# Layer 1 of the fused decoder trunk: expert ordering, first-round expert choice, expert weight prefetch and first dispatch block

A Trainium2 kernel in raw Bass, reviewed for correctness before it was run.

## The reference

~~~python
import jax, jax.numpy as jnp
from jax import lax
import numpy as np
D_MODEL = 1024
BATCH = 1
SEQ = 256
DEPTH = 2
D_MIX = D_MODEL
POOL_WIDTH = D_MIX // 4
POOL_WINDOWS = (2, 4, 8, 16)
POOL_GROUP = POOL_WIDTH // len(POOL_WINDOWS)
QK_NOPE = 128
QK_ROPE = 64
V_HEAD = 128
ATTN_WIDTH = D_MIX - POOL_WIDTH
N_HEADS = ATTN_WIDTH // V_HEAD
Q_LORA = 384
KV_LORA = 256
IN_WIDTH = POOL_WIDTH + Q_LORA + KV_LORA + QK_ROPE
ROPE_THETA = 10000.0
Q_BLOCK = 128
N_EXPERTS = 64
TOP_K = 8
N_GROUPS = 8
TOPK_GROUPS = 4
D_EXPERT = D_MODEL // 4
ROUTED_SCALE = 2.5
DISPATCH_BLOCK = 256
DEEPNORM_ALPHA = (2.0 * DEPTH) ** 0.25
DEEPNORM_BETA = (8.0 * DEPTH) ** -0.25
LN_EPS = 1e-5
RMS_EPS = 1e-6
kernel_name = "hybrid_pool_mla_moe_deepnorm_adaln"
def layer_norm(x, g, b):
    xf = x.astype(jnp.float32)
    mu = xf.mean(-1, keepdims=True)
    var = jnp.square(xf - mu).mean(-1, keepdims=True)
    return ((xf - mu) * lax.rsqrt(var + LN_EPS) * g.astype(jnp.float32) + b.astype(jnp.float32)).astype(x.dtype)
def rms_norm(x, g):
    xf = x.astype(jnp.float32)
    return (xf * lax.rsqrt(jnp.mean(xf * xf, -1, keepdims=True) + RMS_EPS) * g.astype(jnp.float32)).astype(x.dtype)
def apply_rope(x, positions):
    half = QK_ROPE // 2
    inv_freq = ROPE_THETA ** (-jnp.arange(half, dtype=jnp.float32) / half)
    ang = positions.astype(jnp.float32)[..., None] * inv_freq
    cos, sin = jnp.cos(ang), jnp.sin(ang)
    if x.ndim == 4:
        cos, sin = cos[:, :, None, :], sin[:, :, None, :]
    xf = x.astype(jnp.float32)
    x1, x2 = xf[..., :half], xf[..., half:]
    return jnp.concatenate([x1 * cos - x2 * sin, x2 * cos + x1 * sin], axis=-1).astype(x.dtype)
def causal_pool_mixer(u, w_pool, pool_scale):
    S = u.shape[1]
    uf = u.astype(jnp.float32)
    t = jnp.arange(S)
    outs = []
    for gi, w in enumerate(POOL_WINDOWS):
        ug = uf[..., gi * POOL_GROUP:(gi + 1) * POOL_GROUP]
        cs = jnp.cumsum(ug, axis=1)
        lagged = jnp.pad(cs, ((0, 0), (w, 0), (0, 0)))[:, :S]
        count = jnp.minimum(t + 1, w).astype(jnp.float32)[None, :, None]
        token_mix = (cs - lagged) / count - ug
        outs.append(jnp.einsum('bsc,cd->bsd', token_mix.astype(u.dtype), w_pool[gi]))
    return jnp.concatenate(outs, axis=-1) * pool_scale
def mla_mixer(q_lat, kv_lat, k_rope, positions, q_norm_g, kv_norm_g, w_uq, w_ukv):
    B, S, _ = q_lat.shape
    q = (rms_norm(q_lat, q_norm_g) @ w_uq).reshape(B, S, N_HEADS, QK_NOPE + QK_ROPE)
    q_nope, q_rope = q[..., :QK_NOPE], apply_rope(q[..., QK_NOPE:], positions)
    kv = (rms_norm(kv_lat, kv_norm_g) @ w_ukv).reshape(B, S, N_HEADS, QK_NOPE + V_HEAD)
    k_nope, v = kv[..., :QK_NOPE], kv[..., QK_NOPE:]
    k_rope = apply_rope(k_rope, positions)
    scale = (QK_NOPE + QK_ROPE) ** -0.5
    outs = []
    for i in range(S // Q_BLOCK):
        q0, q1 = i * Q_BLOCK, (i + 1) * Q_BLOCK
        s = (jnp.einsum('bqhd,bkhd->bhqk', q_nope[:, q0:q1], k_nope[:, :q1])
             + jnp.einsum('bqhr,bkr->bhqk', q_rope[:, q0:q1], k_rope[:, :q1])).astype(jnp.float32) * scale
        causal = jnp.arange(q0, q1)[:, None] >= jnp.arange(q1)[None, :]
        p = jax.nn.softmax(jnp.where(causal, s, -jnp.inf), axis=-1).astype(v.dtype)
        outs.append(jnp.einsum('bhqk,bkhd->bqhd', p, v[:, :q1]))
    return jnp.concatenate(outs, axis=1).reshape(B, S, ATTN_WIDTH)
def swiglu(x, w_gate, w_up, w_down):
    return (jax.nn.silu(x @ w_gate) * (x @ w_up)) @ w_down
def route(ht, w_router, router_bias):
    T = ht.shape[0]
    scores = jax.nn.sigmoid(ht.astype(jnp.float32) @ w_router.astype(jnp.float32))
    choice = (scores + router_bias.astype(jnp.float32)).reshape(T, N_GROUPS, N_EXPERTS // N_GROUPS)
    group_score = lax.top_k(choice, 2)[0].sum(-1)
    _, top_groups = lax.top_k(group_score, TOPK_GROUPS)
    group_mask = jax.nn.one_hot(top_groups, N_GROUPS, dtype=jnp.float32).sum(1) > 0
    masked = jnp.where(group_mask[:, :, None], choice, -jnp.inf).reshape(T, N_EXPERTS)
    _, idx = lax.top_k(masked, TOP_K)
    w = jnp.take_along_axis(scores, idx, axis=-1)
    w = w / w.sum(-1, keepdims=True) * ROUTED_SCALE
    return idx, w
def routed_moe(h, w_router, router_bias, w_gate, w_up, w_down):
    B, S, D = h.shape
    T = B * S
    ht = h.reshape(T, D)
    idx, gates = route(ht, w_router, router_bias)
    A = T * TOP_K
    flat_e = idx.reshape(A)
    flat_tok = (jnp.arange(A) // TOP_K).astype(jnp.int32)
    flat_g = gates.reshape(A)
    order = jnp.argsort(flat_e)
    e_sorted = flat_e[order]
    counts = jnp.bincount(flat_e, length=N_EXPERTS)
    start = jnp.cumsum(counts) - counts
    padded = (counts + DISPATCH_BLOCK - 1) // DISPATCH_BLOCK * DISPATCH_BLOCK
    pad_end = jnp.cumsum(padded)
    pad_start = pad_end - padded
    dest = pad_start[e_sorted] + (jnp.arange(A) - start[e_sorted])
    P = (-(-A // DISPATCH_BLOCK) + N_EXPERTS) * DISPATCH_BLOCK
    NB = P // DISPATCH_BLOCK
    buf_tok = jnp.zeros((P,), jnp.int32).at[dest].set(flat_tok[order])
    buf_gate = jnp.zeros((P,), jnp.float32).at[dest].set(flat_g[order])
    blk_expert = jnp.minimum(jnp.searchsorted(pad_end, jnp.arange(NB) * DISPATCH_BLOCK, side='right'),
                             N_EXPERTS - 1)
    def expert_block(acc, xs):
        e, tok, g = xs
        y = swiglu(ht[tok], w_gate[e], w_up[e], w_down[e])
        return acc.at[tok].add(g[:, None] * y.astype(jnp.float32)), None
    acc, _ = lax.scan(expert_block, jnp.zeros((T, D), jnp.float32),
                      (blk_expert, buf_tok.reshape(NB, DISPATCH_BLOCK), buf_gate.reshape(NB, DISPATCH_BLOCK)))
    return acc.astype(h.dtype).reshape(B, S, D)
def setup_inputs(seed: int = 0) -> dict:
    key = jax.random.key(seed)
    ks = jax.random.split(key, 26)
    L, D, E, F = DEPTH, D_MODEL, N_EXPERTS, D_EXPERT
    def nrm(k, shape, scale):
        return jax.random.normal(k, shape, jnp.float32) * scale
    return {
        "x": nrm(ks[0], (BATCH, SEQ, D), 1.0),
        "c": nrm(ks[1], (BATCH, D), 1.0),
        "positions": (jnp.arange(SEQ, dtype=jnp.int32)[None, :]
                      + jax.random.randint(ks[2], (BATCH, 1), 0, 4096, dtype=jnp.int32)),
        "w_ada": nrm(ks[3], (L, D, 6 * D), D ** -0.5),
        "b_ada": nrm(ks[4], (L, 6 * D), 0.01),
        "w_in": nrm(ks[5], (L, D, IN_WIDTH), D ** -0.5),
        "q_norm_g": 1.0 + nrm(ks[6], (L, Q_LORA), 0.01),
        "kv_norm_g": 1.0 + nrm(ks[7], (L, KV_LORA), 0.01),
        "w_uq": nrm(ks[8], (L, Q_LORA, N_HEADS * (QK_NOPE + QK_ROPE)), Q_LORA ** -0.5),
        "w_ukv": nrm(ks[9], (L, KV_LORA, N_HEADS * (QK_NOPE + V_HEAD)), KV_LORA ** -0.5),
        "w_pool": nrm(ks[10], (L, len(POOL_WINDOWS), POOL_GROUP, POOL_GROUP), POOL_GROUP ** -0.5),
        "pool_scale": 1.0 + nrm(ks[11], (L, POOL_WIDTH), 0.1),
        "w_out": nrm(ks[12], (L, D_MIX, D), DEEPNORM_BETA * D_MIX ** -0.5),
        "ln1_g": 1.0 + nrm(ks[13], (L, D), 0.01),
        "ln1_b": nrm(ks[14], (L, D), 0.01),
        "w_router": nrm(ks[15], (L, D, E), D ** -0.5),
        "router_bias": nrm(ks[16], (L, E), 0.01),
        "w_exp_gate": nrm(ks[17], (L, E, D, F), D ** -0.5),
        "w_exp_up": nrm(ks[18], (L, E, D, F), D ** -0.5),
        "w_exp_down": nrm(ks[19], (L, E, F, D), DEEPNORM_BETA * F ** -0.5),
        "w_sh_gate": nrm(ks[20], (L, D, F), D ** -0.5),
        "w_sh_up": nrm(ks[21], (L, D, F), D ** -0.5),
        "w_sh_down": nrm(ks[22], (L, F, D), DEEPNORM_BETA * F ** -0.5),
        "ln2_g": 1.0 + nrm(ks[23], (L, D), 0.01),
        "ln2_b": nrm(ks[24], (L, D), 0.01),
    }
def reference(x, c, positions, w_ada, b_ada, w_in, q_norm_g, kv_norm_g, w_uq, w_ukv, w_pool, pool_scale,
              w_out, ln1_g, ln1_b, w_router, router_bias, w_exp_gate, w_exp_up, w_exp_down,
              w_sh_gate, w_sh_up, w_sh_down, ln2_g, ln2_b):
    cond = jax.nn.silu(c)
    split_cols = [POOL_WIDTH, POOL_WIDTH + Q_LORA, POOL_WIDTH + Q_LORA + KV_LORA]
    for l in range(DEPTH):
        mod = (cond @ w_ada[l] + b_ada[l])[:, None, :]
        sh1, sc1, g1, sh2, sc2, g2 = jnp.split(mod, 6, axis=-1)
        h = x * (1.0 + sc1) + sh1
        u, q_lat, kv_lat, k_rope = jnp.split(h @ w_in[l], split_cols, axis=-1)
        pooled = causal_pool_mixer(u, w_pool[l], pool_scale[l])
        attn = mla_mixer(q_lat, kv_lat, k_rope, positions, q_norm_g[l], kv_norm_g[l], w_uq[l], w_ukv[l])
        mixed = jnp.concatenate([pooled, attn], axis=-1) @ w_out[l]
        x = layer_norm(DEEPNORM_ALPHA * x + g1 * mixed, ln1_g[l], ln1_b[l])
        h = x * (1.0 + sc2) + sh2
        ffn = (swiglu(h, w_sh_gate[l], w_sh_up[l], w_sh_down[l])
               + routed_moe(h, w_router[l], router_bias[l], w_exp_gate[l], w_exp_up[l], w_exp_down[l]))
        x = layer_norm(DEEPNORM_ALPHA * x + g2 * ffn, ln2_g[l], ln2_b[l])
    return x
_drawn_inputs = setup_inputs
def setup_inputs(seed=0):
    import zlib
    import numpy as np
    out = dict(_drawn_inputs(seed))
    spreads = {}
    factors = {'q_norm_g': 7.072, 'kv_norm_g': 4.11}
    for name, (base, spread) in spreads.items():
        noise = np.random.default_rng([zlib.crc32(name.encode()), seed]).standard_normal(out[name].shape)
        drawn = base * np.exp(spread * noise) if base else spread * noise
        out[name] = __import__('jax').numpy.asarray(drawn.astype(out[name].dtype))
    for name, factor in factors.items():
        out[name] = (out[name] * factor).astype(out[name].dtype)
    return out
~~~

## The kernel before

This version passed the check below.

Parts that the change does not touch are left out, as marked.

~~~python
from contextlib import ExitStack
import numpy as np
import concourse.bass as bass
from concourse import mybir
P = 128
F32 = mybir.dt.float32
F32R = mybir.dt.float32r
I32 = mybir.dt.int32
ALU = mybir.AluOpType
ACT = mybir.ActivationFunctionType
AX_X = mybir.AxisListType.X
NT = 2
T = NT * P
D = 1024
KT = D // P
L = 2
assert L == 2
WINDOWS = (2, 4, 8, 16)
POOL = 256
QL, KVL, ROPE, NOPE, VH = 384, 256, 64, 128, 128
HALF = ROPE // 2
H = 6
INW = POOL + QL + KVL + ROPE
HW = INW // 2
QW = NOPE + ROPE
E, NG, TOPG, TOPK = 64, 8, 4, 8
F = 256
FT = F // P
PAIR_UNIT = P // 2
QUAD_UNIT = P // 4
RING = 4
SLOTS = 6
HEAD = 2
FORCED = (4, 2)
CYCLES = 10
CYCLE = 6
NROUNDS = HEAD + 2 * CYCLES
assert 2 * HEAD + CYCLES * CYCLE == E
PAIR_RANKS = ((0, 2, 16, 4, 14, 6, 8, 10, 18, 12, 20, 22), (0, 18, 16, 4, 10, 6, 8, 14, 2, 12, 20, 22))
QUAD_RANKS = ((44, 56, 60, 40, 32, 52, 48, 24, 28, 36), (28, 56, 60, 40, 32, 52, 48, 44, 24, 36))
ALPHA = (2.0 * L) ** 0.25
LN_EPS, RMS_EPS = 1e-5, 1e-6
ROUTED = 2.5
SCALE = float(QW) ** -0.5
NEG = -1e30
ADA_W = 2048
ADA_BUFS = 4
ADA_JOBS = ((None, 0, 8), (None, 24, 32))
NEXT_JOB = 16
CHUNKS = 4
CHUNK_W = 2 * D // CHUNKS
P0_W = KT * CHUNK_W
WIN_ORDER = (5, 6, 7, 0, 1, 2, 3, 4)
TWO_PI_PARTS = (6.28125, 0.0019350051879882812, 3.0199159819567396e-07)
MAGIC = 12582912.0
SLOT_W = 3 * KT * F
W2_W = 3456
B0 = 1
MAXB = B0 + L * ((HEAD + CYCLES) * (T // PAIR_UNIT) + CYCLES * (T // QUAD_UNIT))
C_ID = 0
C_MASK = C_ID + P
C_UP = C_MASK + 3 * P
C_ONE = C_UP + P
C_IOTA = C_ONE + P
C_FREQ = C_IOTA + PAIR_UNIT
C_LT = C_FREQ + HALF
C_KEY = C_LT + NG * NG
C_KEYC = C_KEY + L * E
C_NUM = C_KEYC + L
C_ORDER = C_NUM + 1
C_WEIGHT = C_ORDER + L * E
C_STEP = C_WEIGHT + E
C_SEL = C_STEP + T // QUAD_UNIT
C_SEL4 = C_SEL + 1
C_N = C_SEL4 + 4
def shape_constants():
    c = np.zeros((P, C_N), np.float32)
    i = np.arange(P)
    c[:, C_ID:C_ID + P] = np.eye(P)
    causal = np.where(i[:, None] >= i[None, :], 0.0, NEG)
    c[:, C_MASK:C_MASK + P] = causal
    c[:, C_MASK + 2 * P:C_MASK + 3 * P] = causal
    c[:, C_UP:C_UP + P] = i[:, None] < i[None, :]
    c[:, C_ONE:C_ONE + P] = 1.0
    c[:, C_IOTA:C_IOTA + PAIR_UNIT] = np.arange(PAIR_UNIT)[None, :]
    for l in range(L):
        order = [r + g for r in PAIR_RANKS[l][:HEAD] for g in range(2)]
        weight = [1.0] * (2 * HEAD)
        for quad, pair in zip(QUAD_RANKS[l], PAIR_RANKS[l][HEAD:]):
            order += [quad + g for g in range(4)] + [pair + g for g in range(2)]
            weight += [2.0] * 4 + [1.0] * 2
        assert sorted(order) == list(range(E))
        c[:, C_ORDER + l * E:C_ORDER + (l + 1) * E] = np.array(order)[None, :]
    c[:, C_WEIGHT:C_WEIGHT + E] = np.array(weight)[None, :]
    steps = np.arange(T // QUAD_UNIT) * PAIR_UNIT + 0.5
    steps[0] = -1.0
    c[:, C_STEP:C_STEP + T // QUAD_UNIT] = steps[None, :]
    c[:, C_SEL] = i % 32 == 0
    c[:, C_SEL4:C_SEL4 + 4] = i[:, None] == 32 * np.arange(4)[None, :]
    c[:, C_FREQ:C_FREQ + HALF] = (10000.0 ** (-np.arange(HALF) / HALF)).astype(np.float32)[None, :]
    g = np.arange(NG)
    e = np.arange(P)
    for l in range(L):
        key = (E - 1 - e) + np.where(e < FORCED[l], (FORCED[l] - e) * 2.0 ** 20, 0.0)
        c[:, C_KEY + l * E:C_KEY + (l + 1) * E] = key[None, :E]
        c[:, C_KEYC + l] = key
# ... lines 107 to 109 left out
    band = np.zeros((len(WINDOWS), T, T), np.float32)
    for k, w in enumerate(WINDOWS):
        inside = (t[:, None] <= t[None, :]) & (t[:, None] > t[None, :] - w)
        band[k] = inside / np.minimum(t + 1, w)[None, :] - np.eye(T)
# ... lines 114 to 116 left out
def decoder_trunk(nc, x, c, positions, w_ada, b_ada, w_in, q_norm_g, kv_norm_g, w_uq, w_ukv, w_pool,
                  pool_scale, w_out, ln1_g, ln1_b, w_router, router_bias, w_exp_gate, w_exp_up,
                  w_exp_down, w_sh_gate, w_sh_up, w_sh_down, ln2_g, ln2_b, consts_dram, band_dram, out):
    mod_dram = nc.dram_tensor("mod_rows", (L, 6 * D), F32, kind="Internal").ap()
    ds = bass.ds
    with ExitStack() as ctx:
        ctx.enter_context(nc.allow_non_contiguous_dma(reason="short vectors laid on partitions"))
        def sb(name, cols, dt=F32, rows=P):
            return ctx.enter_context(nc.sbuf_tensor(name, [rows, cols], dt))
        def sem(name):
            return ctx.enter_context(nc.semaphore(name))
# ... lines 128 to 133 left out
        scat = ctx.enter_context(nc.sbuf_tensor("scat", [P, T + 2 * D + NT * P], F32R))
        idg = ctx.enter_context(nc.sbuf_tensor("idg", [P, 8 + P + 8], F32R))
# ... lines 136 to 210 left out
        PT = temp[:, 768:1536].rearrange("p (b n) -> p b n", b=2)
# ... lines 212 to 217 left out
        ST = scat[:, 0:T]
        y_hi, y_lo = scat[:, T:T + D], scat[:, T + D:T + 2 * D]
        S = scat[:, T + 2 * D:].rearrange("p (j n) -> p j n", j=NT)
# ... lines 221 to 225 left out
        R = moe(NT * E).rearrange("p (j e) -> p j e", j=NT)
        ghl_at = w2_at + 4 * mt[0]
        moe(2 * NT * E)
        G2 = nc.alloc_sbuf_tensor_at("G2", [P, 2 * NT * E], F32R, offset=ghl_at)[:, :].rearrange("p (s j e) -> p s j e", s=2, j=NT)
        TW = 8 + P
        turn_by = (idg[:, 8:8 + TW], idg[:, 0:TW])
        slot_gates = [idg[:, a:a + 8].rearrange("p (s g) -> p s g", s=2) for a in (8 + P, 0)]
        Rc = moe(NT * 4).rearrange("p (j g) -> p j g", j=NT)
        gslot = moe(1)
        shmid = acc0[:, 3 * 512:4 * 512].rearrange("p (k t) -> p k t", k=FT)
# ... lines 236 to 247 left out
        G = rt(256).rearrange("p (j e) -> p j e", j=NT)
# ... lines 249 to 288 left out
        ps = ctx.enter_context(nc.psum_tensor("ps", [P, 8, 512], F32))
        acc3 = ps[:, 0:4, :].rearrange("p (j h) n -> p j h n", j=NT)
        MOD_BANK = (None, 6, 7)
        LAT_BANK = (4, 5, 7)
        X2_BANK = ((4, 5), (5, 7))
        JOB_BANK = (2, 3, 4, 5, 7)
# ... lines 295 to 300 left out
        ukv_in qr_ready qrT_done qrT_ready scores_done s_ready exp_ready probs_ready pT_done PT_ready pv_done pv_ready
        wout_in mix_done rows1_in rows2_in ln_stats ln_std cols_in t_ready h2A_ready h2D_ready first_link gates_ready
        table_warm back_done order_read gb_turned otab_ready x1_ready x2_ready sum2_ready nmu2_ready var2_ready std2_ready part2_ready
        h2T_done router_in rbias_in logits_done esc_ready sh_up_done R_ready shsil_ready shmid_ready sel_ready
        sh_gate_done rank_done table_ready sh_landed gate_done S_ready gath_done hT_ready gu_done sil_ready mid_ready
# ... lines 306 to 314 left out
        down_landed = [sem(f"down_landed{i}") for i in range(SLOTS // 2)]
        def passed(eng):
            eng.sem_inc(s["waits_passed"], 1)
        def btab_value(eng, r):
            return eng.value_load(btab[0:1, ds(r, 1)], min_val=B0, max_val=MAXB)
        def blocks(eng, r):
            begin = btab_value(eng, r)
            return begin, btab_value(eng, r + 1)
        def placed(eng, place):
            return eng.value_load(otab[0:1, ds(place, 1)], min_val=0, max_val=E - 1)
        block = ctx.enter_context(nc.Block())
        def start_counts(eng, counts="", twice="", ones=()):
            for n in counts.split():
                eng.sem_inc(s[n], B0)
            for n in twice.split():
                eng.sem_inc(s[n], 2 * B0)
            for one in ones:
                eng.sem_inc(one, 1)
        @block.sync
        def _(sp):
            sp.dma_start(c8, c.rearrange("b (k p) -> (b k) p", p=P)).then_inc(s["c_in"], 16)
            sp.dma_start(const[:, :], consts_dram).then_inc(s["consts_in"], 16)
            for i, src in enumerate((ln2_g, ln2_b)):
                sp.dma_start(gb16[i * KT:(i + 1) * KT, :], src[0:1, :].rearrange("a (k p) -> (a k) p", p=P)).then_inc(s["cols2_in"], 16)
            sp.dma_start(posi, positions.rearrange("b (j p) -> p (b j)", p=P)).then_inc(s["pos_in"], 16)
            sp.dma_start(x3, x.rearrange("b (j p) d -> p (b j) d", p=P)).then_inc(s["x_in"], 16)
            def ada_tiles(l, part, kts):
                for kt in kts:
                    n = ADA_JOBS[l][part] + kt
                    sp.wait_ge(ada_used[n % ADA_BUFS], n // ADA_BUFS + 1)
                    src = w_ada[ds(l, 1), kt * P:(kt + 1) * P, part * ADA_W:(part + 1) * ADA_W]
                    sp.dma_start(ada[n % ADA_BUFS], src.rearrange("a p (g n) -> p (a g) n", g=4)).then_inc(ada_landed[n % ADA_BUFS], 16)
            def next_tiles(kts):
# ... lines 348 to 352 left out
            def ada_bias(l, part):
                src = b_ada[ds(l, 1), part * ADA_W:(part + 1) * ADA_W]
                for g in range(4):
                    sp.dma_start(mod_bias[part][32 * g:32 * g + 32, :],
                                 src[:, g * 512:(g + 1) * 512].to_broadcast([32, 512])).then_inc(s[f"bias{part}_in"], 16)
            def store_mod(l, part):
                sp.wait_ge(s["mod_val_ready"], l * 2 + part)
                dst = mod_dram[ds(l, 1), part * ADA_W:(part + 1) * ADA_W].rearrange("a (g n) -> (a g) n", g=4)
                sp.dma_start(dst, mod_val[part][0:P:32, :]).then_inc(s["mod_written"], 16)
            def lay(w, l):
                return w[ds(l, 1)]
            def load_gate_up(l, half, slots, experts):
                dst, w = ((gate_w, w_exp_gate), (up_w, w_exp_up))[half]
                for slot, e in zip(slots, experts):
                    src = w[ds(l, 1), ds(e, 1)].rearrange("a b (p k) f -> p (a b k) f", k=KT)
                    sp.dma_start(dst(slot), src).then_inc(gu_landed[half][slot // 2], 16)
            def load_down(l, slots, experts):
                for slot, e in zip(slots, experts):
                    sp.dma_start(down_w(slot), w_exp_down[ds(l, 1), ds(e, 1)].rearrange("a b (p k) d -> p (a b k) d", k=FT)).then_inc(down_landed[slot // 2], 16)
            def row(dst, src, sm_):
                sp.dma_start(dst, src.to_broadcast([P, D])).then_inc(sm_, 16)
            def load_w_in(l, first, end, piece):
                src = lay(w_in, l).rearrange("a (k p) n -> p (a k) n", p=P)
# ... lines 376 to 380 left out
            def load_pool(l):
                for g in range(2):
                    sp.dma_start(wpool3[:, g, :], w_pool[ds(l, 1), 2 * g:2 * g + 2].rearrange("a g c d -> (a g c) d")).then_inc(s["wpool_in"], 16)
            def load_uq(l):
                sp.dma_start(uq3, lay(w_uq, l).rearrange("a (k p) n -> p (a k) n", p=P)).then_inc(s["uq_in"], 16)
# ... lines 386 to 392 left out
            for l in range(L):
                def mod_row(dst, m, sm_):
                    row(dst, mod_dram[ds(l, 1), m * D:(m + 1) * D], sm_)
                if l == 0:
                    for ck in range(CHUNKS):
# ... lines 398 to 411 left out
                    ada_bias(0, 1)
                    ada_bias(0, 2)
                else:
                    quads, used = btab_value(sp, NROUNDS - 1), btab_value(sp, NROUNDS)
                    sp.wait_ge(s["down_done"], quads * 2)
                    passed(sp)
                    load_w_in(1, 5, 8, 3)
                    sp.wait_ge(s["gath_done"], (used + 1) * 2)
                    passed(sp)
                    load_w_in(1, 0, 3, 0)
                    load_w_in(1, 3, 5, 1)
                    sp.wait_ge(s["layer_ready"], 1)
                    ada_bias(1, 1)
                    ada_bias(1, 2)
                    vectors(1)
                    sp.dma_start(band_sb, band_dram).then_inc(s["band_in"], 16)
                    load_uq(1)
                    load_pool(1)
                    load_ukv(1)
                    ada_tiles(1, 1, (0, 1, 2, 3))
                sp.wait_ge(s["proj_done"], (l + 1) * NT)
                if l:
                    sp.wait_ge(s["x2_ready"], NT)
                def load_w_out(first, end):
                    src = lay(w_out, l).rearrange("a (k p) n -> p (a k) n", p=P)
                    sp.dma_start(wout3[:, first:end, :], src[:, first:end, :]).then_inc(s["wout_in"], 16)
                ada_tiles(l, 1, (4, 5, 6, 7))
                ada_tiles(l, 2, (0, 1, 2, 3))
                sp.dma_start(router3, lay(w_router, l).rearrange("a (p k) e -> p (a k) e", k=KT)).then_inc(s["router_in"], 16)
                row(lng_row, lay(ln1_g, l), s["rows1_in"])
                row(lnb_row, lay(ln1_b, l), s["rows1_in"])
                for dst, src in ((g1_col, lay(ln1_g, l)), (b1_col, lay(ln1_b, l))):
                    sp.dma_start(dst, src.rearrange("a (p k) -> p (a k)", k=KT)).then_inc(s["cols_in"], 16)
                sp.wait_ge(s["jobs_done"], (l + 1) * 12)
                sp.dma_start(rbias, lay(router_bias, l).to_broadcast([P, E])).then_inc(s["rbias_in"], 16)
                load_w_out(0, 4)
                load_w_out(4, 8)
                ada_tiles(l, 2, (4, 5, 6, 7))
                sp.wait_ge(s["scores_done"], (l + 1) * H)
                if l == 0:
                    sp.wait_ge(s["acc0_zeroed"], 2)
                    sp.dma_start(acc0[0:1, :], b_ada[1:2, 0:ADA_W]).then_inc(s["acc0_bias_in"], 16)
                    next_tiles((0, 1, 2, 3))
                store_mod(l, 1)
                store_mod(l, 2)
                if l == 0:
                    next_tiles((4,))
                sp.wait_ge(s["mod_written"], (l + 1) * 32)
                mod_row(g_row, 2, s["rows1_in"])
                for dst, m in ((sc2_col, 4), (sh2_col, 3)):
                    sp.dma_start(dst, mod_dram[ds(l, 1), m * D:(m + 1) * D].rearrange("a (p k) -> p (a k)", k=KT)).then_inc(s["cols_in"], 16)
                if l == 0:
                    next_tiles((5, 6, 7))
                sp.wait_ge(s["pv_ready"], (l + 1) * H)
                sp.dma_start(gate_w(3), lay(w_sh_gate, l).rearrange("a (p k) f -> p (a k) f", k=KT)).then_inc(s["sh_landed"], 16)
                sp.dma_start(up_w(3), lay(w_sh_up, l).rearrange("a (p k) f -> p (a k) f", k=KT)).then_inc(s["sh_landed"], 16)
                sp.dma_start(down_w(3), lay(w_sh_down, l).rearrange("a (k p) d -> p (a k) d", p=P)).then_inc(s["sh_landed"], 16)
                if l == 0:
                    for n in range(NEXT_JOB + 4, NEXT_JOB + 7):
                        sp.wait_ge(ada_used[n % ADA_BUFS], n // ADA_BUFS + 2)
                for half in range(2):
                    load_gate_up(l, half, (0,), (0,))
                load_down(l, (0,), (0,))
                for half in range(2):
                    load_gate_up(l, half, (1,), (1,))
                load_down(l, (1,), (1,))
                if l == 0:
                    for half in range(2):
                        load_gate_up(l, half, (2,), (2,))
                    load_down(l, (2,), (2,))
                sp.wait_ge(s["x1_ready"], l + 1)
                mod_row(g_row, 5, s["rows2_in"])
                row(lng_row, lay(ln2_g, l), s["rows2_in"])
                row(lnb_row, lay(ln2_b, l), s["rows2_in"])
                sp.wait_ge(s["otab_ready"], l + 1)
                passed(sp)
                if l == 0:
                    later = [placed(sp, 2 * HEAD + g) for g in range(2)]
                    for half in range(2):
                        load_gate_up(l, half, (5,), later[1:])
                    sp.wait_ge(s["sh_up_done"], l + 1)
                    passed(sp)
                    for slot, e in ((3, 3), (4, later[0])):
                        for half in range(2):
                            load_gate_up(l, half, (slot,), (e,))
                    load_down(l, (5,), later[1:])
                    sp.wait_ge(s["sh_free"], l + 2)
                    passed(sp)
                    load_down(l, (3,), (3,))
                    sp.wait_ge(s["gates_split"], 2 * l + 2)
                    passed(sp)
                    load_down(l, (4,), later[:1])
                else:
                    experts = [placed(sp, FORCED[l] + g) for g in range(2)]
                    for half in range(2):
                        load_gate_up(l, half, (2,), experts[:1])
                    sp.wait_ge(s["sh_up_done"], l + 1)
                    passed(sp)
                    for half in range(2):
                        load_gate_up(l, half, (3,), experts[1:])
                    load_down(l, (2,), experts[:1])
                    sp.wait_ge(s["sh_free"], l + 2)
                    passed(sp)
                    load_down(l, (3,), experts[1:])
                    sp.wait_ge(s["gates_split"], 2 * l + 2)
                    passed(sp)
                    experts = [placed(sp, 2 * HEAD + g) for g in range(2)]
                    for half in range(2):
                        load_gate_up(l, half, (4, 5), experts)
                    load_down(l, (4, 5), experts)
                sp.wait_ge(s["table_ready"], l + 2)
                passed(sp)
                def refill(l, q, used_round, place):
                    used = btab_value(sp, used_round + 1)
                    experts = [placed(sp, place + g) for g in range(2)]
                    slots = (2 * q, 2 * q + 1)
                    sp.wait_ge(s["gate_done"], used)
                    passed(sp)
                    load_gate_up(l, 0, slots, experts)
                    sp.wait_ge(s["gu_done"], used)
                    passed(sp)
                    load_gate_up(l, 1, slots, experts)
                    sp.wait_ge(s["down_done"], used * 2)
                    passed(sp)
                    load_down(l, slots, experts)
                refill(l, 0, 0, 2 * HEAD + 2)
                refill(l, 1, 1, 2 * HEAD + 4)
                with sp.Fori(1, CYCLES) as i:
                    refill(l, 2, i * 2 + HEAD - 2, i * CYCLE + 2 * HEAD)
                    refill(l, 0, i * 2 + HEAD - 2, i * CYCLE + 2 * HEAD + 2)
                    refill(l, 1, i * 2 + HEAD - 1, i * CYCLE + 2 * HEAD + 4)
            for j in range(NT):
                for half in range(2):
                    q = slice(half * 512, (half + 1) * 512)
                    sp.wait_ge(s["x2_ready"], (L - 1) * NT + 2 * j + half + 1)
                    sp.dma_start(out[0, j * P:(j + 1) * P, q], x3[:, j, q]).then_inc(s["out_done"], 16)
            sp.wait_ge(s["out_done"], 2 * NT * 16)
        @block.tensor
        def _(pe):
            mm = nc.tensor.matmul
            tr = nc.tensor.transpose
            start_counts(pe, "gate_done gu_done midT_done ST_done scat_done", "gath_done gT_done down_done",
                         [s["sh_free"], *ada_used])
            pe.wait_ge(s["consts_in"], 16)
            pe.wait_ge(s["c_in"], 16)
            tr(ps[:, 4, 0:KT], c8, ident[0:KT, 0:KT]).then_inc(s["cT_done"], 1)
            pe.wait_ge(s["cols2_in"], 32)
            tr(ps[:, 0, 0:2 * KT], gb16, ident[0:2 * KT, 0:2 * KT]).then_inc(s["gb_turned"], 1)
            pe.wait_ge(s["c32_ready"], 1)
            def keep_busy(bank, n, width=512):
                for _ in range(n):
                    mm(ps[:, bank, 0:width], ident, steady[:, 0:width], start=True, stop=True)
            def modulation(l, part, kts):
                for kt in kts:
# ... lines 566 to 579 left out
            for l in range(L):
# ... lines 581 to 614 left out
                else:
# ... lines 616 to 625 left out
                    for j in range(NT):
                        for i, kt in enumerate(WIN_ORDER):
                            if j == 0 and i in (0, 3, 6):
                                pe.wait_ge(win_landed[(3, 0, 1)[i // 3]], 32)
# ... lines 630 to 857 left out
                for rd in range(NROUNDS):
# ... lines 859 to 870 left out
                    with pe.Fori(begin, end) as b:
# ... lines 872 to 874 left out
                        def project(weights, bank):
                            for kt in range(KT):
                                for g, k in enumerate(slots):
                                    last = mm(ps[unit * g:unit * g + unit, bank, 0:F], hTb[:, kt, unit * g:unit * g + unit],
                                              weights(k)[:, kt, :], start=kt == 0, stop=kt == KT - 1)
# ... lines 880 to 894 left out
                        def down(half, bank):
                            for f in range(FT):
                                for g, k in enumerate(slots):
                                    last = mm(ps[unit * g:unit * g + unit, bank, :], midT[:, f, unit * g:unit * g + unit],
                                              down_w(k)[:, f, half * 512:(half + 1) * 512], start=f == 0, stop=f == FT - 1)
# ... lines 900 to 925 left out
        def _(act):
# ... lines 927 to 934 left out
            act.wait_ge(s["cT_done"], 1)
            fn(c32v, ps[:, 4, 0:KT].unsqueeze(2).to_broadcast([P, KT, 32]), ACT.Silu).then_inc(s["c32_ready"], 1)
            act.wait_ge(s["ang_ready"], 1)
            fn(sinv, ang, ACT.Sin)
            fn(cosv, red, ACT.Sin).then_inc(s["rope_ready"], 1)
            for l in range(L):
# ... lines 941 to 947 left out
                else:
                    table_for(ACT.Sqrt)
                    for j in range(NT):
                        act.wait_ge(s["ln_stats"], NT + j + 1)
                        fn(std[:, j:j + 1], mv[:, j, 1:2], ACT.Sqrt, bias=eps_ln).then_inc(s["ln_std"], 1)
                        act.wait_ge(s["modl_ready"], CHUNKS + 1)
                        for i, kt in enumerate(WIN_ORDER):
                            if i in (0, 3):
                                act.wait_ge(s["xT_done"], CHUNKS + 2 * j + (1 if i == 0 else 2))
# ... lines 957 to 1036 left out
                    passed(act)
                    fn(G_sb[:, half * 512:(half + 1) * 512], ps[:, B_0 + half, :], ACT.Copy).then_inc(s["G_ready"], 1)
                def gathered_T(b, half):
                    act.wait_ge(s["gT_done"], (b + l) * 2 + half + 1)
                    passed(act)
                    fn(hTb[:, 4 * half:4 * half + 4, :], ps[:, B_1 - half, :].rearrange("p (k n) -> p k n", k=4), ACT.Copy).then_inc(s["hT_ready"], 1)
                b0 = B0 if l == 0 else total
                for half in range(2):
                    gathered(b0, half)
                for half in range(2):
                    gathered_T(b0, half)
                act.wait_ge(s["table_ready"], l + 2)
                passed(act)
                with act.Fori(0, NROUNDS) as r:
                    begin, end = blocks(act, r)
                    with act.Fori(begin, end) as b:
                        act.wait_ge(s["gate_done"], b + 1)
                        act.wait_ge(s["mid_ready"], b)
                        fn(sil, ps[:, B_F, 0:F], ACT.Silu).then_inc(s["sil_ready"], 1)
                        for half in range(2):
                            gathered(b + 1, half)
                        for half in range(2):
                            gathered_T(b + 1, half)
                total = btab_value(act, NROUNDS)
                if l + 1 < L:
                    continue
                table_for(ACT.Sqrt)
                for j in range(NT):
                    n = j + 1
                    act.wait_ge(s["sum2_ready"], n)
                    passed(act)
                    fn(G_sb, t3[:, j, :], ACT.Identity, scale=-1.0 / D, accum_out=nmu[:, j:j + 1]).then_inc(s["nmu2_ready"], 1)
                    act.wait_ge(s["nmu2_ready"], n)
                    fn(G_sb, t3[:, j, :], ACT.Square, bias=nmu[:, j:j + 1], accum_out=ssd[:, j:j + 1]).then_inc(s["var2_ready"], 1)
                    act.wait_ge(s["var2_ready"], n)
                    fn(std[:, j:j + 1], ssd[:, j:j + 1], ACT.Sqrt, scale=1.0 / D, bias=eps_ln).then_inc(s["std2_ready"], 1)
        @block.gpsimd
        def _(pool):
            eng = nc.gpsimd
            start_counts(pool, "S_ready rc_ready dist_ready")
            eng.memset(acc0[:, :], 0.0).then_inc(s["acc0_zeroed"], 1)
            eng.memset(eps_ln, LN_EPS)
            eng.memset(eps_rms, RMS_EPS).then_inc(s["eps_set"], 1)
            pool.wait_ge(s["consts_in"], 16)
            eng.tensor_copy(idg[:, 8:8 + P], ident).then_inc(s["ident_ready"], 1)
            for l in range(L):
                def one_hot(count, n):
                    shape = [P, NT, n, P // n]
                    iota = const[:, C_IOTA:C_IOTA + P // n].unsqueeze(1).unsqueeze(1).to_broadcast(shape)
                    eng.tensor_tensor(S.rearrange("p j (g n) -> p j g n", g=n), iota,
                                      Rc[:, :, 0:n].unsqueeze(3).to_broadcast(shape), ALU.subtract).then_inc(s["dist_ready"], 1)
                    pool.wait_ge(s["dist_ready"], count)
                    passed(pool)
                    return eng.tensor_scalar(S, S, 0.0, None, ALU.is_equal)
                if l == 0:
                    pool.wait_ge(s["mod1_summed"], 1)
                    eng.memset(acc0[:, :], 0.0).then_inc(s["acc0_zeroed"], 1)
                first = B0 if l == 0 else last
                pool.wait_ge(s["R_ready"], l + 1)
                passed(pool)
                eng.tensor_copy(Rc[:, :, 0:2], R[:, :, 0:2]).then_inc(s["first_link"], 1)
                pool.wait_ge(s["first_link"], l + 1)
                passed(pool)
                one_hot(first + 2 * l + 1, 2).then_inc(s["S_ready"], 1)
                pool.wait_ge(s["gates_split"], 2 * l + 2)
                passed(pool)
                for g in range(2):
                    for j in range(NT):
                        last = eng.tensor_copy(slot_gates[j][:, :, 2 * g:2 * g + 2], G2[:, :, j, g:g + 1].to_broadcast([P, 2, 2]))
                last.then_inc(s["gates_ready"], 1)
                pool.wait_ge(s["ST_done"], first + l + 1)
                passed(pool)
                pool.wait_ge(s["table_ready"], l + 2)
                passed(pool)
                def one_round(rd, place, n):
                    begin, end = blocks(pool, rd)
                    copies = l * NROUNDS + rd
                    experts = [placed(pool, place + g) for g in range(n)]
                    pool.wait_ge(s["ST_done"], begin + l)
                    pool.wait_ge(s["rc_ready"], copies + begin)
                    passed(pool)
                    width = 4 // n
                    for g, e in enumerate(experts):
                        cols = slice(g * width, (g + 1) * width)
                        for j in range(NT):
                            eng.tensor_copy(slot_gates[j][:, :, cols], G2[:, :, j, ds(e, 1)].to_broadcast([P, 2, width]))
                        last = eng.tensor_copy(Rc[:, :, g:g + 1], R[:, :, ds(e, 1)])
                    last.then_inc(s["rc_ready"], 1)
                    with pool.Fori(begin, end) as b:
                        pool.wait_ge(s["rc_ready"], copies + 1 + b)
                        pool.wait_ge(s["ST_done"], b + l)
                        one_hot(b + 2 * l + 2, n).then_inc(s["S_ready"], 1)
                        eng.tensor_scalar(Rc[:, :, 0:n], Rc[:, :, 0:n], -float(width * QUAD_UNIT), None, ALU.add).then_inc(s["rc_ready"], 1)
                for rd in range(HEAD):
                    one_round(rd, 2 * rd, 2)
                with pool.Fori(0, CYCLES) as i:
                    one_round(i * 2 + HEAD, i * CYCLE + 2 * HEAD, 4)
                    one_round(i * 2 + HEAD + 1, i * CYCLE + 2 * HEAD + 4, 2)
                last = btab_value(pool, NROUNDS)
                pool.wait_ge(s["rc_ready"], (l + 1) * NROUNDS + last)
                pool.wait_ge(s["ST_done"], last + l)
                one_hot(last + 2 * l + 2, 2).then_inc(s["S_ready"], 1)
        @block.vector
        def _(dve):
            v = nc.vector
            links = [0, 0]
            start_counts(dve, "mid_ready midT_ready ST_ready y0_ready y1_ready", "hi_ready")
            def plink(ins):
                links[1] += 1
                ins.then_inc(s["dve_link"], 1)
                dve.wait_ge(s["dve_link"], links[1])
            plink(v.memset(ubase, float(B0)))
            v.tensor_copy(btab[0:1, NROUNDS:NROUNDS + 1], ubase).then_inc(s["table_ready"], 1)
            dve.wait_ge(s["pos_in"], 16)
            dve.wait_ge(s["consts_in"], 16)
            plink(v.tensor_copy(posf, posi))
            for j in range(NT):
                ins = v.tensor_scalar(ang[:, j, :], freq, posf[:, j:j + 1], None, ALU.mult)
            plink(ins)
            def reduce_angle(dst, quarter):
                plink(v.tensor_scalar(turns, ang, 0.15915494309189535, 0.25 * quarter, ALU.mult, ALU.add))
                plink(v.tensor_scalar(turns, turns, MAGIC, None, ALU.add))
                plink(v.tensor_scalar(turns, turns, -MAGIC, None, ALU.add))
                src = ang
                for part in TWO_PI_PARTS:
                    plink(v.scalar_tensor_tensor(dst, turns, -part, src, ALU.mult, ALU.add))
                    src = dst
                if quarter:
                    plink(v.tensor_scalar(dst, dst, 1.5707963267948966, None, ALU.add))
# ... lines 1166 to 1170 left out
            for l in range(L):
# ... lines 1172 to 1262 left out
                for j in range(NT):
# ... lines 1264 to 1266 left out
                    o1, o2 = qr4[:, j, :, 0:HALF], qr4[:, j, :, HALF:ROPE]
                    co = cosv[:, j, :].unsqueeze(1).to_broadcast([P, H, HALF])
                    si = sinv[:, j, :].unsqueeze(1).to_broadcast([P, H, HALF])
                    v.tensor_tensor(o1, q1, co, ALU.mult)
                    v.tensor_tensor(o2, q2, co, ALU.mult)
# ... lines 1272 to 1339 left out
                link(v.reciprocal(score, score))
                link(v.tensor_tensor(choice, score, rbias.unsqueeze(1).to_broadcast([P, NT, E]), ALU.add), own=True)
                ch = choice.rearrange("p j (g n) -> p (j g) n", g=NG)
                t2 = top2.rearrange("p (g n) -> p g n", n=8)
# ... lines 1344 to 1346 left out
                link(v.tensor_tensor(gs.rearrange("p j g -> p (j g)"), t2[:, :, 0], t2[:, :, 1], ALU.add))
                other = gs.unsqueeze(2).to_broadcast([P, NT, NG, NG])
                own = gs.unsqueeze(3).to_broadcast([P, NT, NG, NG])
                lower = const[:, C_LT:C_LT + NG * NG].rearrange("p (a b) -> p a b", a=NG)
                v.tensor_tensor(cmp1, other, own, ALU.is_gt)
# ... lines 1352 to 1359 left out
                m4 = masked.rearrange("p j (g n) -> p (j g) n", g=NG)
                keep = grank.rearrange("p j g -> p (j g)").unsqueeze(2).to_broadcast([P, NT * NG, 8])
                drop = gs.rearrange("p j g -> p (j g)").unsqueeze(2).to_broadcast([P, NT * NG, 8])
                link(v.tensor_tensor(m4, ch, keep, ALU.mult))
                link(v.tensor_tensor(m4, m4, drop, ALU.add), own=True)
# ... lines 1365 to 1388 left out
                for n in range(4):
                    if n == 1:
                        dve.wait_ge(s["order_done"], l + 1)
                        v.tensor_copy(otab[0:1, :], ps[0:1, 0, 5 * E:6 * E]).then_inc(s["otab_ready"], 1)
                        v.tensor_tensor(kweighted, ps[0:1, 0, 4 * E:5 * E], const[0:1, C_WEIGHT:C_WEIGHT + E],
                                        ALU.mult).then_inc(s["order_read"], 1)
# ... lines 1395 to 1402 left out
                steps = T // QUAD_UNIT
                link(v.tensor_tensor(kabove, kweighted.unsqueeze(2).to_broadcast([1, E, steps]),
                                     const[0:1, C_STEP:C_STEP + steps].unsqueeze(1).to_broadcast([1, E, steps]), ALU.is_gt))
                link(v.tensor_reduce(kcnt, kabove, AX_X, ALU.add))
                v.tensor_reduce(kmax[:, 0:HEAD], kcnt[:, 0:2 * HEAD].rearrange("p (r n) -> p r n", n=2), AX_X, ALU.max)
                kc = kcnt[:, 2 * HEAD:E].rearrange("p (c n) -> p c n", n=CYCLE)
                km = kmax[:, HEAD:NROUNDS].rearrange("p (c r) -> p c r", r=2)
                for rd, (a, b) in enumerate(((0, 4), (4, 6))):
                    ins = v.tensor_reduce(km[:, :, rd:rd + 1], kc[:, :, a:b].unsqueeze(2), AX_X, ALU.max)
                link(ins)
# ... lines 1413 to 1421 left out
                link(ins)
                v.tensor_copy(G2[:, 0], G).then_inc(s["gates_split"], 1)
                dve.wait_ge(s["gates_split"], 2 * l + 1)
                v.tensor_tensor(G2[:, 1], G, G2[:, 0].bitcast(F32), ALU.subtract).then_inc(s["gates_split"], 1)
                dve.wait_ge(s["table_ready"], l + 2)
                passed(dve)
# ... lines 1428 to 1487 left out
_INS = ["x", "c", "positions", "w_ada", "b_ada", "w_in", "q_norm_g", "kv_norm_g", "w_uq", "w_ukv", "w_pool",
        "pool_scale", "w_out", "ln1_g", "ln1_b", "w_router", "router_bias", "w_exp_gate", "w_exp_up",
        "w_exp_down", "w_sh_gate", "w_sh_up", "w_sh_down", "ln2_g", "ln2_b"]
def kernel(**inputs):
# ... lines 1492 to 1496 left out
    for name in _INS + ["consts", "band"]:
        a = np.ascontiguousarray({"consts": consts, "band": band}[name] if name in ("consts", "band") else inputs[name])
        arrays[f"in_{name}"] = a
        args.append(nc.dram_tensor(f"in_{name}", a.shape, mybir.dt.from_np(a.dtype), kind="ExternalInput").ap())
    out = nc.dram_tensor("out_x", (1, T, D), F32, kind="ExternalOutput").ap()
# ... lines 1502 to 1505 left out
~~~

## The change

Layer 0 keeps its fixed opening experts, so their weights can be fetched before routing is known. Layer 1 stops forcing experts 0 and 1 to the front and takes its first pair from the order table like every other pair, with a new rank sequence for its pair and quad rounds. The DMA queue fetches slots 0 and 1 of layer 1 once the table is ready, and GpSimd reads the same two table entries to build the first one-hot block and its gates.

~~~diff
--- before.py
+++ after.py
@@ -30,15 +30,15 @@
 QUAD_UNIT = P // 4
 RING = 4
 SLOTS = 6
 HEAD = 2
-FORCED = (4, 2)
+FORCED = (4, 0)
 CYCLES = 10
 CYCLE = 6
 NROUNDS = HEAD + 2 * CYCLES
 assert 2 * HEAD + CYCLES * CYCLE == E
-PAIR_RANKS = ((0, 2, 16, 4, 14, 6, 8, 10, 18, 12, 20, 22), (0, 18, 16, 4, 10, 6, 8, 14, 2, 12, 20, 22))
-QUAD_RANKS = ((44, 56, 60, 40, 32, 52, 48, 24, 28, 36), (28, 56, 60, 40, 32, 52, 48, 44, 24, 36))
+PAIR_RANKS = ((0, 2, 16, 4, 14, 6, 8, 10, 18, 12, 20, 22), (16, 8, 2, 14, 10, 6, 4, 18, 0, 22, 20, 12))
+QUAD_RANKS = ((44, 56, 60, 40, 32, 52, 48, 24, 28, 36), (40, 36, 24, 60, 52, 48, 28, 44, 56, 32))
 ALPHA = (2.0 * L) ** 0.25
 LN_EPS, RMS_EPS = 1e-5, 1e-6
 ROUTED = 2.5
 SCALE = float(QW) ** -0.5
@@ -468,18 +468,12 @@
                 sp.dma_start(down_w(3), lay(w_sh_down, l).rearrange("a (k p) d -> p (a k) d", p=P)).then_inc(s["sh_landed"], 16)
                 if l == 0:
                     for n in range(NEXT_JOB + 4, NEXT_JOB + 7):
                         sp.wait_ge(ada_used[n % ADA_BUFS], n // ADA_BUFS + 2)
-                for half in range(2):
-                    load_gate_up(l, half, (0,), (0,))
-                load_down(l, (0,), (0,))
-                for half in range(2):
-                    load_gate_up(l, half, (1,), (1,))
-                load_down(l, (1,), (1,))
-                if l == 0:
+                for slot in range(FORCED[l])[:3]:
                     for half in range(2):
-                        load_gate_up(l, half, (2,), (2,))
-                    load_down(l, (2,), (2,))
+                        load_gate_up(l, half, (slot,), (slot,))
+                    load_down(l, (slot,), (slot,))
                 sp.wait_ge(s["x1_ready"], l + 1)
                 mod_row(g_row, 5, s["rows2_in"])
                 row(lng_row, lay(ln2_g, l), s["rows2_in"])
                 row(lnb_row, lay(ln2_b, l), s["rows2_in"])
@@ -501,9 +495,13 @@
                     sp.wait_ge(s["gates_split"], 2 * l + 2)
                     passed(sp)
                     load_down(l, (4,), later[:1])
                 else:
-                    experts = [placed(sp, FORCED[l] + g) for g in range(2)]
+                    experts = [placed(sp, g) for g in range(2)]
+                    for half in range(2):
+                        load_gate_up(l, half, (0, 1), experts)
+                    load_down(l, (0, 1), experts)
+                    experts = [placed(sp, 2 + g) for g in range(2)]
                     for half in range(2):
                         load_gate_up(l, half, (2,), experts[:1])
                     sp.wait_ge(s["sh_up_done"], l + 1)
                     passed(sp)
@@ -1093,17 +1091,24 @@
                     eng.memset(acc0[:, :], 0.0).then_inc(s["acc0_zeroed"], 1)
                 first = B0 if l == 0 else last
                 pool.wait_ge(s["R_ready"], l + 1)
                 passed(pool)
-                eng.tensor_copy(Rc[:, :, 0:2], R[:, :, 0:2]).then_inc(s["first_link"], 1)
+                firsts = list(range(2))
+                if FORCED[l] == 0:
+                    pool.wait_ge(s["otab_ready"], l + 1)
+                    passed(pool)
+                    firsts = [placed(pool, g) for g in range(2)]
+                for g, e in enumerate(firsts):
+                    last = eng.tensor_copy(Rc[:, :, g:g + 1], R[:, :, ds(e, 1)])
+                last.then_inc(s["first_link"], 1)
                 pool.wait_ge(s["first_link"], l + 1)
                 passed(pool)
                 one_hot(first + 2 * l + 1, 2).then_inc(s["S_ready"], 1)
                 pool.wait_ge(s["gates_split"], 2 * l + 2)
                 passed(pool)
                 for g in range(2):
                     for j in range(NT):
-                        last = eng.tensor_copy(slot_gates[j][:, :, 2 * g:2 * g + 2], G2[:, :, j, g:g + 1].to_broadcast([P, 2, 2]))
+                        last = eng.tensor_copy(slot_gates[j][:, :, 2 * g:2 * g + 2], G2[:, :, j, ds(firsts[g], 1)].to_broadcast([P, 2, 2]))
                 last.then_inc(s["gates_ready"], 1)
                 pool.wait_ge(s["ST_done"], first + l + 1)
                 passed(pool)
                 pool.wait_ge(s["table_ready"], l + 2)
~~~

## The check

The check is the build for the chip, then a run in the instruction-level simulator with its race detector on. The run must end, and the outputs must be finite and agree with the reference within bounds. The ways it can end:

A. it passes
B. a data race: two accesses to the same memory (SBUF, PSUM or DRAM) that nothing orders, a PSUM bank conflict among them
C. a semaphore race: a wait that different increments can meet, or an increment or clear that is not ordered with a wait and can change what the wait sees
D. deadlock or hang: instructions wait on each other for ever, whether the build finds the cycle, the simulator stops, or the run times out
E. NaN or inf turns up in an output or on the way
F. wrong values: finite, but they differ from the reference by more than the check allows
G. a read of memory that was never written or still holds another tile's data, or an access out of bounds
H. the build refuses the kernel: no space, an operand or instruction that the hardware rules do not allow, or a check of the builder such as low-precision accumulation
I. the chip stops the program with an error

## The review, before the run

**Rank tables.** The new layer 1 pairs start at 16, 8, 2, 14, 10, 6, 4, 18, 0, 22, 20, 12, which is every even number from 0 to 22 once. The quads start at 40, 36, 24, 60, 52, 48, 28, 44, 56, 32, which is every multiple of 4 from 24 to 60 once. `assert sorted(order) == list(range(E))` holds.

With `FORCED[1] = 0`, `e < FORCED[l]` is never true and the key term is plain `E - 1 - e`. Trip counts come from `kmax` over the real counts, so any arrangement is covered. A pair needs at most 4 blocks and a quad at most 8, so `MAXB` still bounds the table.

**Weight slots.** `range(4)[:3]` loads slots 0, 1 and 2 for layer 0, as before. `range(0)[:3]` loads nothing for layer 1.

In the `else` branch, slots (0, 1) take places 0 and 1, slots 2 and 3 take `placed(sp, 2 + g)`, and slots (4, 5) take places 4 and 5. This matches the rounds and the later `refill` calls. Each of `gu_landed[half][0]` and `down_landed[0]` still gets 2 × 16 for this fill, so the PE counts are unchanged. The loads move later on one in-order queue, so every earlier wait that freed those bytes still precedes them.

**otab.** DVE is its only writer, with `.then_inc(s["otab_ready"], 1)` once per layer. SP and GpSimd both wait for `l + 1`, which is 2 here, before reading. Nothing writes `otab` after layer 1, so the new early reads add no write-after-read hazard. No increment of `otab_ready` follows this wait.

**R, Rc, G2.** `R_ready` precedes the copies, and the `otab_ready` wait sits even later in DVE order. A register-indexed read over all of `R` is therefore covered. The two `Rc` copies signal once through `first_link`, the same pattern as `rc_ready` in `one_round`. `G2` is read only after `gates_split` reaches `2 * l + 2`, so both its parts are written. Shapes equal those in `one_round`, and `ds` with a Python int is already used by `btab_value(sp, NROUNDS)`.

**Counts and names.** `dist_ready`, `S_ready`, `rc_ready`, `first_link` and `gates_ready` each get the same increments as before. `first` captures the old `last` before `last` is reused for instructions. `firsts` lives in registers across several waits. `one_round` already keeps `begin` and `end` across up to four further loads, so this is not a new demand in kind.

**Consistency of the first block.** The first one-hot and the first gates use places 0 and 1. Round 0 re-copies `Rc` and `slot_gates` from places 0 and 1, and SP loads the same places. Layer 0 still agrees, because ranks 0 and 1 are forced to experts 0 and 1.

**Least trusted place.** The new `pool.wait_ge(s["otab_ready"], l + 1)` sits before the first one-hot. It creates the chain PE order matmul → `order_done` → DVE `otab` copy → Pool → `S_ready` → PE first gather. If the hidden PE code issues that gather before the order matmul, or DVE needs the gather's result before `n == 1`, layer 1 deadlocks.

The visible code closes part of this. The gated transposes need `gates_ready`, hence `gates_split`, which DVE issues after the order read. They must therefore already follow the order matmul. ACT reaches `gathered(b0, half)` just before its `table_ready` wait, so the gather appears late there too. DVE's visible steps up to `otab_ready` wait for nothing from Pool. The order matmul is also on the path to `table_ready`, so it is natural for PE to issue it first. The PE lines themselves are not shown, so this suspicion is only mostly closed.

**Races and numerics.** The Pool change only adds ordering to the gather, so existing PSUM orderings cannot weaken. Values change only through the order of fp32 accumulation.

A 0.77, B 0.03, C 0.03, D 0.10, E 0.01, F 0.02, G 0.01, H 0.02, I 0.01

Forecast: A

## The result

The version passed the check. It also gave the right result on a Trainium2 chip.

## An earlier try

An earlier version of this change gave wrong values:

~~~text
output 0 (1, 256, 1024): relative error 4.010e-02 (under 2e-2 is asked for); farthest at (0, 18, 38): -1.9350404739379883 for -2.5945911407470703
~~~

From that version to this one:

~~~diff
--- before.py
+++ after.py
@@ -1086,27 +1086,34 @@
                     pool.wait_ge(s["dist_ready"], count)
                     passed(pool)
                     return eng.tensor_scalar(S, S, 0.0, None, ALU.is_equal)
                 if l == 0:
                     pool.wait_ge(s["mod1_summed"], 1)
                     eng.memset(acc0[:, :], 0.0).then_inc(s["acc0_zeroed"], 1)
                 first = B0 if l == 0 else last
                 pool.wait_ge(s["R_ready"], l + 1)
                 passed(pool)
-                eng.tensor_copy(Rc[:, :, 0:2], R[:, :, 0:2]).then_inc(s["first_link"], 1)
+                firsts = list(range(2))
+                if FORCED[l] == 0:
+                    pool.wait_ge(s["otab_ready"], l + 1)
+                    passed(pool)
+                    firsts = [placed(pool, g) for g in range(2)]
+                for g, e in enumerate(firsts):
+                    last = eng.tensor_copy(Rc[:, :, g:g + 1], R[:, :, ds(e, 1)])
+                last.then_inc(s["first_link"], 1)
                 pool.wait_ge(s["first_link"], l + 1)
                 passed(pool)
                 one_hot(first + 2 * l + 1, 2).then_inc(s["S_ready"], 1)
                 pool.wait_ge(s["gates_split"], 2 * l + 2)
                 passed(pool)
                 for g in range(2):
                     for j in range(NT):
-                        last = eng.tensor_copy(slot_gates[j][:, :, 2 * g:2 * g + 2], G2[:, :, j, g:g + 1].to_broadcast([P, 2, 2]))
+                        last = eng.tensor_copy(slot_gates[j][:, :, 2 * g:2 * g + 2], G2[:, :, j, ds(firsts[g], 1)].to_broadcast([P, 2, 2]))
                 last.then_inc(s["gates_ready"], 1)
                 pool.wait_ge(s["ST_done"], first + l + 1)
                 passed(pool)
                 pool.wait_ge(s["table_ready"], l + 2)
                 passed(pool)
                 def one_round(rd, place, n):
                     begin, end = blocks(pool, rd)
                     copies = l * NROUNDS + rd
                     experts = [placed(pool, place + g) for g in range(n)]
~~~

## Which parts matter

Each of these was run through the same check:

- the change without its part at lines 34 to 34 (from `FORCED = (4, 2)`) of the kernel before: failed with a data race ("RaceCondition: Single-core race (core 0) / WRITE(ring) without proper synchronization with prior op WRITE(ring) that updates gu_landed0_0 to 368, but this WRITE only waited on gu_landed0_0 >= 352. Both are SDMA packets (numbered per (queue, engine) ring, over the whole run, in the order their producers registered them): prior is packets on HWDGE queue of SP (qSPDynamicHW) engines 0,1,2,3,4,5,6,7,8,9,10,11,12,13,14,15 (#331 on engine 0); current is packets on HWDGE queue of SP (qSPDynamicHW) engines 0,1,2,3,4,5,6,7,8,9,10,11,12,13,14,15 (#340 on engine 0)")
- the change without its part at lines 39 to 40 (from `PAIR_RANKS = ((0, 2, 16, 4, 14, 6, 8, 10, 18, 12, 20, 22), (0, 18, 16,`) of the kernel before: passed the check

## Why

**One choice, several places.** `FORCED[1] = 0` means that places 0 and 1 of layer 1 no longer have to hold experts 0 and 1. Two engines must then agree on the first pair. SP picks its weights, and GpSimd picks its tokens and gates.

SP uses `experts = [placed(sp, g) for g in range(2)]` with `load_gate_up(l, half, (0, 1), experts)` and `load_down(l, (0, 1), experts)`. GpSimd uses `firsts = [placed(pool, g) for g in range(2)]` for both `Rc` and `slot_gates`. Both read the same two words of `otab`.

**The earlier try decides this point.** The step from it to the passing version touches only the GpSimd part. The earlier try therefore already had SP load the experts at places 0 and 1. It still copied `R[:, :, 0:2]` and gated with `G2[:, :, j, g:g + 1]`, which belong to experts 0 and 1.

The new layer 1 ranks begin with 16, so place 0 holds the expert of rank 16 rather than a forced expert 0. So GpSimd built the first one-hot and the first gates for one pair while SP had loaded the weights of another. The values were finite, with relative error 4.010e-02 against 2e-2. Whether the tokens or the gates did more of the damage is not run separately.

**Order of the table read.** DVE writes `otab` with `.then_inc(s["otab_ready"], 1)`, once per layer. GpSimd waits for `l + 1`, which is 2 in layer 1, before `placed`. Without that wait GpSimd could read layer 0's order or race the copy (not run). `R_ready` covers `R`, and `gates_split` at `2 * l + 2` covers both parts of `G2`. The last `Rc` copy signals `first_link` before `one_hot` reads `Rc`.

**One fill of slots 0 and 1 per opening.** `for slot in range(FORCED[l])[:3]` runs for slots 0, 1 and 2 in layer 0 and not at all in layer 1. The `else` branch then does the only opening fill of slots 0 and 1.

The run that kept `FORCED = (4, 2)` shows the slip. The early loop fills slots 0 and 1 of layer 1, and the `else` branch fills them again with no wait for the first fill between the two.

The figures in the message count out:
- In layer 0, pair 0 of `gu_landed[0]` gets one opening fill, one `refill(l, 0, 0, ...)` and nine from `sp.Fori(1, CYCLES)`.
- That is 11 fills of 2 × 16, or 352.
- The early load of slot 0 in layer 1 raises it to 368.
- The second load of slot 0 "only waited on gu_landed0_0 >= 352".

The Trainium skill, "DMA: Bandwidth & Descriptors", says that one queue does not order two DMAs, so program order on SP is no defence.

**The new rank tables are not needed for correctness.** The run with the old `PAIR_RANKS` and `QUAD_RANKS` passed. In layer 1 the weights, tokens, gates and trip counts follow the table, so by the visible code other permutations of ranks 0 to 63 should work too (not run). Layer 0 is different: its places 0 to 3 must still hold ranks 0 to 3, because its opening loads name experts 0 to 3. What the new tables gain is not shown.

**No cycle from the new wait.** GpSimd's first one-hot now waits for DVE's `otab` copy, which waits for `order_done`. The run ended, so PE does not need that one-hot before it signals `order_done`. The PE lines that would show this are left out. How the first one-hot relates to the one that round 0 builds again also depends on lines left out.

## On a chip

The given result says that the version was also right on a Trainium2 chip. On a chip the order of DMA writes can depend on timing: by the Trainium skill, "DMA: Bandwidth & Descriptors", DMAs on one queue may finish their writes out of order, so only semaphore waits protect the reused slots. How many chip runs were made, and with what inputs, is not shown.

## The review in hindsight

The forecast was right. The deciding step was "The first one-hot and the first gates use places 0 and 1. Round 0 re-copies `Rc` and `slot_gates` from places 0 and 1, and SP loads the same places." The earlier try failed exactly where that agreement was missing.

The slot count was right too. The review noted that `range(0)[:3]` "loads nothing for layer 1" and that each semaphore still gets 2 × 16 for the fill. The run with `FORCED = (4, 2)` is the case where that stops being true, and it raced.

The suspicion of a deadlock through `otab_ready` was a fair use of doubt, since the PE order is left out. One argument in it covers less than the suspicion. That the steps needing `gates_ready` must follow the order matmul holds, but it says nothing about the gather, which in the review's chain follows `S_ready`. The review admitted that the point was "only mostly closed", and the finished run closed it.

The review treated the rank tables as safe because they are permutations. The run with the old tables, which are permutations too, passed as well.

## What to carry to other kernels

When a fixed index becomes a table lookup, list every engine that used the fixed index and check that weights, token selection and gates all moved together. If only some move, the result can be finite but wrong. When a prefetch moves to a later branch, check that the early one is really gone: two fills of one slot with no wait for the first between them race, even on one DMA queue. Counting the completion semaphore up to that point helps to show which fill a wait covers, provided that no later DMA on the same semaphore can help to fill the count that the wait asks for.
